# A change to a kernel

A Trainium2 kernel in raw Bass. Each change is traced through the code before it is run; then its result is given, and at the end why.

## The inputs

From the reference program:

~~~python
D_MODEL = 1024
BATCH = 1
SEQ = 1024
DEPTH = 1
D_MIX = D_MODEL
M_HEADS = 4
M_DH = 96
M_W = M_HEADS * M_DH
M_CHUNK = 64
M_CONV = 4
A_HEADS = 6
A_KV = 2
A_DH = 64
A_W = A_HEADS * A_DH
A_KVW = A_KV * A_DH
WINDOW = 128
S_HEADS = 4
S_DH = 64
S_W = S_HEADS * S_DH
S_BLOCK = 128
EPS = 1e-6
SPLITS = (M_W, M_W, M_HEADS, M_HEADS, M_W,
          A_W, A_KVW, A_KVW, A_W,
          S_W, S_W, S_W, S_W)
N_IN = int(sum(SPLITS))
OFFSETS = tuple(int(o) for o in np.cumsum(SPLITS)[:-1])
DEPTH_2 = 2
N_EVEN = (DEPTH_2 + 1) // 2
N_ODD = DEPTH_2 // 2
NSA_HEADS = 8
HEAD_DIM = 64
KV_GROUPS = 2
HEADS_PER_GROUP = NSA_HEADS // KV_GROUPS
N_BRANCH = 3
CMP_BLOCK = 32
CMP_STRIDE = 16
CMP_HIDDEN = 128
SEL_BLOCK = 64
SEL_TOPK = 8
WINDOW_2 = 512
Q_BLOCK = 128
FORCE_BONUS = 1e4
NEG = -1e30
POOL_WIDTH = D_MODEL // 2
POOL_WINDOWS = (2, 4, 8, 16)
POOL_GROUPS = len(POOL_WINDOWS)
POOL_GROUP_DIM = POOL_WIDTH // POOL_GROUPS
NSA_WIDTH = NSA_HEADS * HEAD_DIM
CONV_WIDTH = 31
def setup_inputs(seed=0):
    out = dict(first_inputs(seed))
    for name, value in second_inputs(seed + 1).items():
        if name != "x":
            out[name + "_2"] = value
    return out
def setup_inputs(seed=0):
    import zlib
    import numpy as np
    out = dict(_drawn_inputs(seed))
    spreads = {}
    factors = {'g_post': 2.948,
     'm_conv_b': 6.396,
     'm_b_i': 64.0,
     'm_norm_g': 4.623,
     'm_skip': 7.615,
     'a_sinks': 43.937,
     'cmp_pos_k_2': 29.645,
     'conv_b_pw1_2': 6.078,
     'conv_b_dw_2': 3.332,
     'conv_ln_b_2': 6.388,
     'conv_b_pw2_2': 3.951,
     'cmp_pos_v_2': 3.131}
    for name, (base, spread) in spreads.items():
        noise = np.random.default_rng([zlib.crc32(name.encode()), seed]).standard_normal(out[name].shape)
        drawn = base * np.exp(spread * noise) if base else spread * noise
        out[name] = __import__('jax').numpy.asarray(drawn.astype(out[name].dtype))
    for name, factor in factors.items():
        out[name] = (out[name] * factor).astype(out[name].dtype)
    return out
~~~

## The kernel

This version passes the check below. Parts that the changes do not touch are left out, as marked.

~~~python
import concourse.bass as bass
from concourse import mybir
from contextlib import ExitStack
F32 = mybir.dt.float32
F32R = mybir.dt.float32r
ALU = mybir.AluOpType
ACT = mybir.ActivationFunctionType
AX = mybir.AxisListType
P = 128
S = 1024
D = 1024
KC = D // P
TB = S // P
EPS = 1e-6
# ... lines 15 to 38 left out
SLOT = KC * VGW
(V_C, V_BMOD, V_GPRE, V_GPOST, V_MIX, V_FFN, V_BPW1, V_BDW, V_LNG, V_LNB, V_BPW2) = (
    0, 8, 32, 40, 48, 64, 80, 96, 104, 112, 120)
V_WDW, V_FINAL = 128, 376
V_CW, V_CB, V_NG, V_SKIP, V_PS = 384, 400, 404, 408, 412
V_POS = 416
N_COLS = 448
# ... lines 46 to 49 left out
def build(nc, x, c, w_mod, b_mod, g_pre, g_post, w_in, m_conv_w, m_conv_b, m_wq, m_wk, m_b_i, m_b_f,
# ... lines 51 to 55 left out
    with ExitStack() as ctx:
# ... lines 57 to 65 left out
        def sem(name):
            return ctx.enter_context(nc.semaphore(name))
        A_RING = 4 * KC * S
        A_SC = A_RING + 4 * 2 * SLOT
        A_SMALL = A_SC + 4 * 4 * S
        A_MAIN = A_SMALL + 4352
        A_BIG = A_MAIN + 4 * KC * S
        A_DISTS = A_BIG + 4 * FC * S
        xt = place("xt", [P, KC, S], 0)
        qt = place("qt", [P, N_H, S], 0, F32R)
        ring = place("ring", [P, 2, SLOT], A_RING)
        ring_parts = place("ring_parts", [P, 2, SLOT], A_RING, F32R)
        sc = place("sc", [P, 4, S], A_SC)
        cols = place("cols", [P, N_COLS], A_SMALL)
        ident = place("ident", [P, P], A_SMALL + 1792)
        ones = place("ones", [P, P], A_SMALL + 2304)
        stat = place("stat", [P, 16, 4], A_SMALL + 2816)
        misc = place("misc", [P, 288], A_SMALL + 3072)
        ht = place("ht", [P, KC, S], A_MAIN)
# ... lines 85 to 89 left out
        h_part = [place("h_" + part_, [P, KC, S], A_MAIN + 32768 * p_, F32R) for p_, part_ in enumerate(("high", "low"))]
        w_part = [place("w_" + part_, [P, 2, KC * GC], A_MAIN + 65536 + 16384 * p_, F32R)
                  for p_, part_ in enumerate(("high", "low"))]
        act_part = [place("act_" + part_, [P, 2, 2, S], A_MAIN + 98304 + 16384 * p_, F32R)
                    for p_, part_ in enumerate(("high", "low"))]
# ... lines 95 to 98 left out
        ps = ctx.enter_context(nc.psum_tensor("ps", [P, 4096], F32))
        def bank(b, n=1):
            return ps[:, 512 * b:512 * (b + n)]
        def part(a, shape=None, parts=P):
            n = 1
            for s_ in shape:
                n *= s_
            v = big[0:parts, a:a + n]
            if len(shape) == 2:
                return v.rearrange("p (a b) -> p a b", a=shape[0])
# ... lines 109 to 114 stand in the diff
        mz = part(9216, (M_H, S), M_D)
        cu = place("cu", [M_D, M_H, S], 0)
        mkt = place("mkt", [M_D, M_H, S], 16384)
        mk = part(5120, (TB, M_H, M_D))
        qk = part(8192, (2, M_H, M_D), M_D)
        mu = part(13312, (M_H, S + 3), M_D)
# ... lines 121 to 147 left out
        vb = part(20768, (N_G, P))
        hid = part(21024, (2, N_CMP + 1))
        hbias = part(21152, (2,))
        cdist = part(21156, (TB, N_CMP))
        force = part(21664, (TB, 16))
        imp = part(21792, (16 * 6,))
# ... lines 154 to 160 stand in the diff
        root_sum, root_col = misc[:, 272:280], misc[:, 280:288]
        w2k, w2v = misc[:, 64:192], misc[:, 192:256]
        zp = part(8192, (KC, 2, HALF))
        zc = zp[:, :, :, 0:S // 2]
        flat_sc = sc[:, :, :].rearrange("p a b -> p (a b)")
        tap_tiles = flat_sc[:, 0:3 * CONV_W * 32].rearrange("p (c t n) -> p c t n", c=3, t=CONV_W)
# ... lines 167 to 170 left out
        sum_taps = part(22144, (N_EVEN, KC))
        s = Signals()
        s.w_used = sem("w_used")
        s.par_in = sem("par_in")
        s.x_in = sem("x_in")
        s.small_in = sem("small_in")
# ... lines 177 to 186 stand in the diff
        s.rs_made = sem("rs_made")
        s.rs_wide = sem("rs_wide")
        s.sum_done = sem("sum_done")
        s.h_mul = sem("h_mul")
        s.h_hi = sem("h_hi")
        s.h_ok = sem("h_ok")
# ... lines 193 to 274 left out
        s.cmp_hid = sem("cmp_hid")
        s.cmp_h2 = sem("cmp_h2")
        s.cmp_copied = sem("cmp_copied")
        s.pool_d = sem("pool_d")
        s.pool_mm = sem("pool_mm")
        s.mean_done = sem("mean_done")
# ... lines 281 to 290 stand in the diff
        T_YM = len(tiles)
        tiles += [1] * 2
        T_OUT = len(tiles)
        tiles += [1] * 2
        T_NIN = len(tiles)
        NIN_TILES = "kv_c w1 q q w1 k v u u".split()
        tiles += [{"kv_c": 1, "w1": 1, "q": 4, "k": 2, "v": 2, "u": 1}[kind] for kind in NIN_TILES]
        T_POOL = len(tiles)
        tiles += [1]
        T_MIX = len(tiles)
        tiles += [1] * KC
        T_F = []
        T_F.append(len(tiles)); tiles += [1] * G_T
        T_PW1 = len(tiles)
        tiles += [1] * 2 * KC
        T_PW2 = len(tiles)
        tiles += [1] * KC
        T_F.append(len(tiles)); tiles += [1] * G_T
        arrives = [16 * sum(tiles[t % 2:t + 1:2]) for t in range(len(tiles))]
        SPLIT = [T_MIX <= t for t in range(len(tiles))]
        def splits(t):
            return sum(SPLIT[0:t + 1])
        def freed(t):
# ... lines 314 to 319 stand in the diff
            return [ring_parts[:, t % 2, KC * P * (1 + p_):KC * P * (2 + p_)] for p_ in range(2)]
        def slot(t, parts=P):
            return ring[0:parts, t % 2, :]
        def tile_of(t, k, n):
            return slot(t)[:, 0:k * n].rearrange("p (k n) -> p k n", k=k)
# ... lines 325 to 366 left out
        def nsa_table():
            units, banks, pieces, turns, rows = [], [0] * 4, 0, 0, 0
            for o, i in enumerate(NSA_ORDER):
                for br, kind in enumerate(("cmp", "win", "sel")):
# ... lines 371 to 408 left out
        N_PAR = 21
# ... lines 410 to 433 left out
        def _(sp):
            def load(dst, src, arrived):
                sp.dma_start(dst, src).then_inc(arrived, 16)
            for half in range(2):
                load(big[:, 4096 * half:4096 * half + 4096].rearrange("p (t d) -> p t d", d=D),
# ... lines 439 to 445 stand in the diff
            load(r0[V_GPRE:V_GPRE + 8, :], g_pre[0].rearrange("(a b) -> a b", b=P), s.par_in)
            load(r0[V_GPOST:V_GPOST + 8, :], g_post[0].rearrange("(a b) -> a b", b=P), s.par_in)
            load(r0[V_MIX:V_MIX + 16, :], mix_norm_2.rearrange("l (a b) -> (l a) b", b=P), s.par_in)
            load(r0[V_FFN:V_FFN + 16, :], ffn_norm_2.rearrange("l (a b) -> (l a) b", b=P), s.par_in)
            load(r0[V_BPW1:V_BPW1 + 16, :], conv_b_pw1_2[0].rearrange("(a b) -> a b", b=P), s.par_in)
            load(r0[V_BDW:V_BDW + 8, :], conv_b_dw_2[0].rearrange("(a b) -> a b", b=P), s.par_in)
            load(r0[V_LNG:V_LNG + 8, :], conv_ln_g_2[0].rearrange("(a b) -> a b", b=P), s.par_in)
            load(r0[V_LNB:V_LNB + 8, :], conv_ln_b_2[0].rearrange("(a b) -> a b", b=P), s.par_in)
            load(r0[V_BPW2:V_BPW2 + 8, :], conv_b_pw2_2[0].rearrange("(a b) -> a b", b=P), s.par_in)
            wdw = conv_w_dw_2[0].rearrange("t (a b) -> (t a) b", b=P)
            load(r1, wdw[0:P, :], s.par_in)
            load(r2[0:120, :], wdw[P:248, :], s.par_in)
            load(r2[120:128, :], final_norm_2.rearrange("(a b) -> a b", b=P), s.par_in)
            sp.wait_ge(s.const_ok, 1)
            load(r3[0:16, 0:96], m_conv_w[0].rearrange("t (a b) -> (t a) b", b=96), s.par_in)
            load(r3[16:20, 0:96], m_conv_b[0].rearrange("(a b) -> a b", b=96), s.par_in)
            load(r3[20:24, 0:96], m_norm_g[0].rearrange("(a b) -> a b", b=96), s.par_in)
            load(r3[24:28, 0:96], m_skip[0].rearrange("(a b) -> a b", b=96), s.par_in)
            load(r3[28:32, :], pool_scale_2[0].rearrange("(a b) -> a b", b=P), s.par_in)
            for i, pos in enumerate((cmp_pos_k_2, cmp_pos_v_2)):
                load(r4[16 * i:16 * i + 16, :], pos[0].rearrange("(i two) d -> i (two d)", two=2), s.par_in)
            load(misc[0:4, 0:1], m_b_i[0].rearrange("(h o) -> h o", o=1), s.small_in)
            load(misc[0:4, 1:2], m_b_f[0].rearrange("(h o) -> h o", o=1), s.small_in)
            load(misc[:, 2:8], a_sinks[0:1, :].to_broadcast([P, A_H]), s.small_in)
            load(w2k[:, 0:64], cmp_k_w2_2[0], s.small_in)
            load(w2k[:, 64:128], cmp_k_w2_2[0], s.small_in)
            load(w2v, cmp_v_w2_2[0], s.small_in)
# ... lines 473 to 478 stand in the diff
                w, at, pairs = tile_of(t, KC, sum(n for _, n in pieces)), 0, []
                for c0, n in pieces:
# ... lines 481 to 488 stand in the diff
            sp.wait_ge(s.mod_done, 1)
            load(qk[:, 0], m_wq[0].rearrange("h d e -> d h e"), s.qk_in)
            load(qk[:, 1], m_wk[0].rearrange("h d e -> d h e"), s.qk_in)
            joined(T_AZ, win_v, ((C_AZ, A_W),))
            joined(T_SZ, win_v, ((C_SZ, S_W),))
# ... lines 494 to 499 left out
            for i in range(2):
                t = T_YM + i
                tile(t, (slot(t, M_D)[:, 0:2048].rearrange("p (k n) -> p k n", k=4),
                         w_out[0][0:M_W, 512 * i:512 * i + 512].rearrange("(k p) n -> p k n", p=M_D)))
            for i in range(2):
                t = T_OUT + i
                tile(t, (tile_of(t, 5, 512), w_out[0][M_W:D, 512 * i:512 * i + 512].rearrange("(k p) n -> p k n", p=P)))
            done = {"w1": 0, "q": 0, "u": 0}
            for at, kind in enumerate(NIN_TILES):
# ... lines 509 to 512 left out
                elif kind == "k":
                    joined(t, nin_v, ((768, 128), (1024, 128)))
                elif kind == "v":
                    joined(t, nin_v, ((896, 128), (1152, 152)))
                elif kind == "u":
                    joined(t, nin_v, ((1304 + 256 * i, 256),))
                elif kind == "q":
# ... lines 520 to 527 left out
            tile(t, (slot(t)[:, 0:512].rearrange("p (g e) -> p g e", g=4), pool_w_2[0].rearrange("g c e -> c g e")))
# ... lines 529 to 532 left out
            def ffn_tiles(l):
# ... lines 534 to 537 left out
                for m in range(2):
                    sp.wait_ge(s.g_out, (J_MIX, J_PW2)[l] + 7 + m)
                tile(t0, (tile_of(t0, KC, GC), gv[:, :, 0:GC]))
                tile(t0 + 1, (tile_of(t0 + 1, KC, GC), uv[:, :, 0:GC]))
                with nc.sync.Fori(0, (G_N - 1) // 2) as i:
                    for r in range(2):
                        for j in range(3):
                            t = t0 + 2 + 3 * r + j
                            sp.wait_ge(s.w_split, i * 6 + (W_S[l] + t - 1 - t0))
                            dst = tile_of(t, KC, GC) if j < 2 else tile_of(t, 2, D)
                            src = ((gv, uv)[j][:, :, bass.ds(i * (2 * GC) + GC * (r + 1), GC)] if j < 2
                                   else dv[:, bass.ds(i * 4 + 2 * r, 2), :])
                            load(dst, src, w_ready[t % 2])
                t = t0 + LAST
                tile(t, (tile_of(t, 2, D), dv[:, FC - 2:FC, :]))
# ... lines 553 to 555 left out
            for i in range(KC):
                for j in range(2):
                    t = T_PW1 + 2 * i + j
                    c0 = (D if j == 0 else 0) + P * i
                    tile(t, (tile_of(t, KC, P), p1_v[:, :, c0:c0 + P]))
            for i in range(KC):
                t = T_PW2 + i
                if i < 2:
                    sp.wait_ge((s.gate_out, s.up_out)[i], N_PW + KC)
                tile(t, (tile_of(t, KC, P), p2_v[:, :, P * i:P * i + P]))
            ffn_tiles(1)
            with nc.sync.Fori(0, TB // 2) as i:
                for j in range(2):
                    sp.wait_ge(s.out_ready, i * 2 + (j + 1))
                    sp.dma_start(out[0].rearrange("(t p) d -> p t d", p=P)[:, bass.ds(i * 2 + j, 1), :],
                                 sc[:, j:j + 1, :]).then_inc(out_done[j], 16)
            for j in range(2):
                sp.wait_ge(out_done[j], 16 * TB // 2)
        @block.tensor
        def _(pe):
            mm = pe.matmul
            def need(t):
                pe.wait_ge(w_ready[t % 2], arrives[t])
# ... lines 579 to 582 left out
            def feature_chunk(j, w, kk, src, m, norm=None, between=None):
                o = group(j)
                for half in range(2):
                    if half and between is not None:
                        between()
                    for k in range(kk):
                        if norm is not None and half == 0:
                            pe.wait_ge(s.h_ok, H_OK[norm] + k + 1)
                        last = mm(o[0:m, 512 * half:512 * half + 512], w(k), src(k)[:, 512 * half:512 * half + 512],
                                  start=k == 0, stop=k == kk - 1)
                last.then_inc(s.g_out, 1)
# ... lines 594 to 608 stand in the diff
                last.then_inc(s.tr_done, 1)
            def spread(n):
                pe.wait_ge(s.rs_made, n + 1)
                for t in range(TB):
                    last = mm(ps[:, 3072 + P * t:3072 + P * t + P], root_col[:, t:t + 1].to_broadcast([P, P]), ident[:, :],
                              start=True, stop=True)
                last.then_inc(s.rs_wide, 1)
            def norm_sum(n):
                pe.wait_ge(s.sq_used, 8 * n + 8)
# ... lines 618 to 631 stand in the diff
            def wide(t, n, c0, m, count, norm=None):
                w = tile_of(t, KC, n)
                for i in range(count):
                    feature_chunk(j[0], lambda k: w[:, k, c0 + m * i:c0 + m * i + m], KC, hs, m,
                                  norm if i == 0 else None)
                    j[0] += 1
            def tokens(t, n, c0, m, per, stride):
                w = tile_of(t, KC, n)
                for i in range(TB // per):
                    o = group(j[0])
                    for b in range(per):
                        for k in range(KC):
                            last = mm(o[:, stride * b:stride * b + m], ht[:, k, P * (per * i + b):P * (per * i + b) + P],
# ... lines 645 to 647 left out
            def gates_turned():
                pe.wait_ge(g_free[0], (J_IN + 4) // 2 + 1)
                for g in range(2):
                    for t in range(TB):
                        last = pe.transpose(ps[0:4, 2048 + 1024 * g + P * t:2048 + 1024 * g + P * t + P],
                                            gi[:, t, 4 * g:4 * g + 4], ident[:, :])
                last.then_inc(s.gates_up, 1)
            def rows_turned():
                pe.wait_ge(s.rows_d, 1)
                for t in range(TB):
                    pe.transpose(ps[:, 2048 + P * t:2048 + P * t + P], sc[:, 0, P * t:P * t + P], ident[:, :])
                for h in range(M_H):
                    last = mm(ps[:, 3072 + TB * h:3072 + TB * h + TB], selr[:, h, :], mrow[:, 2, :], start=True, stop=True)
                last.then_inc(s.rowcols, 1)
            def filled(n):
# ... lines 663 to 671 left out
                last = mm(bank(6 + f % 2)[0:m, :], tile_of(t, KC, width)[:, k, m * c_:m * c_ + m],
                          ht[:, k, 512 * (f % 2):512 * (f % 2) + 512], start=k == 0, stop=k == KC - 1)
# ... lines 674 to 695 left out
            for n in range(2 * M_H):
# ... lines 697 to 702 left out
                for half in range(2):
                    last = mm(ps[0:M_D, 1024 * (n % 2) + 512 * half:1024 * (n % 2) + 512 * half + 512],
# ... lines 705 to 707 left out
            for t in range(TB):
                if t >= 2:
                    pe.wait_ge(s.ktok_copied, t - 1)
                for h in range(M_H):
                    last = mm(ps[:, 2048 + 512 * (t % 2) + M_D * h:2048 + 512 * (t % 2) + M_D * h + M_D],
# ... lines 713 to 716 left out
            for t in range(TB):
                for h in range(M_H):
                    mm(ps[:, P * h:P * h + P], mkt[:, h, P * t:P * t + P], mq[:, h, P * t:P * t + P],
                       start=True, stop=True)
                for h in range(M_H):
                    last = mm(ps[:, 512 + P * h:512 + P * h + P], selr[:, h, :], sc[0:4, 1, P * t:P * t + P],
# ... lines 723 to 728 left out
                for h in range(M_H):
                    mm(ps[:, 2048 + 97 * h:2048 + 97 * h + 97], mq[:, h, P * t:P * t + P], ct[:, h, :],
                       start=True, stop=True)
                for h in range(M_H):
                    mm(ps[0:M_D, 1024 + 97 * h:1024 + 97 * h + 97], mk[:, t, h, :], mv[:, t, h, :],
# ... lines 734 to 736 left out
                for h in range(M_H):
                    last = mm(ps[:, 2560 + 97 * h:2560 + 97 * h + 97], sc[:, 3 * (t % 2), P * h:P * h + P],
# ... lines 739 to 979 left out
            def split_mm(o, part_, w, rows, start, stop):
                return mm(o, w, rows, start=start and part_ == 0, stop=stop and part_ == 2)
            def gates_and_ups(l, i, group_, norm=None):
                q = 3 * group_ - 1 if group_ else 0
                n = N_F[l] + 2 * group_
                for kind in range(2):
# ... lines 986 to 995 left out
                    for k, m, half in order:
                        if norm is not None and kind == 0 and m + half == 0:
                            pe.wait_ge(s.h_ok, H_OK[norm] + k + 1)
                        for p_, (wp_, rp_) in enumerate(PASSES):
# ... lines 1000 to 1003 left out
            def downs(l, i, group_, after):
# ... lines 1005 to 1009 left out
                for c_ in range(KC):
# ... lines 1011 to 1014 left out
                    for half in range(2):
                        for k in range(2):
                            for p_, (wp_, rp_) in enumerate(PASSES):
# ... lines 1018 to 1034 left out
            def tap_sums(c_, parity):
                n = PE_CONV[c_]
                for t in range(CONV_W):
                    plane, m = (t + parity) % 2, (t + parity) // 2
                    for i in range(4):
                        rows = slice(32 * i, 32 * i + 32)
                        j_ = t % 4
                        last = mm(bank(4 * parity + i)[32 * j_:32 * j_ + 32, :], tap_tiles[rows, c_, t, :],
                                  zp[rows, n, plane, m:m + 512], start=t < 4, stop=t >= CONV_W - 4)
                last.then_inc(s.conv_out, 1)
            def fold(c_, parity):
                pe.wait_ge(s.conv_taken, 2 * c_ + 2 - parity)
                for i in range(4):
                    last = mm(bank(4 * parity)[32 * i:32 * i + 32, :], stacked, quarter_sums[4 * parity + i],
# ... lines 1049 to 1051 left out
            for c_, n in enumerate(PE_CONV):
# ... lines 1053 to 1062 left out
            for k in range(KC):
# ... lines 1064 to 1067 left out
                for half in range(2):
                    last = mm(bank(2 + half), ones[:, :], zc[:, k, half, :], start=k == 0, stop=k == KC - 1)
# ... lines 1070 to 1080 left out
            for t in range(TB):
                if t >= 2:
                    pe.wait_ge(s.out_ready, t - 1)
                for k in range(KC):
                    last = pe.transpose(ps[:, 1024 * (t % 2) + P * k:1024 * (t % 2) + P * k + P],
                                        ht[:, k, P * t:P * t + P], ident[:, :])
                last.then_inc(s.ft_done, 1)
        @block.scalar
        def _(a):
            f = a.activation
            chained = [0]
            def chain(ins):
# ... lines 1093 to 1100 stand in the diff
                f(sc[:, k % 2, :], src[:, k, :], ACT.Square).then_inc(s.sq_ready, 1)
            def root(n, eps=EPS):
# ... lines 1103 to 1112 stand in the diff
                a.wait_ge(s.h_mul, k + 1)
                f(ht[:, k, :], ht[:, k, :], ACT.Identity, bias=misc[:, 16 + k:17 + k]).then_inc(s.h_ok, 1)
            def copy_out(j, jobs):
                for outs, m, per, stride, pieces, funcs, scale in jobs:
                    a.wait_ge(s.g_out, j + 1)
                    src = bank(2 * (j % 2), 2)[0:m, :]
                    for i, (o, func) in enumerate(zip(outs, funcs)):
# ... lines 1120 to 1129 left out
            a.dma_start(x_kept, xt[:, :, :]).then_inc(s.x_spilled, 16)
            w8 = A_D ** -0.5
            cp = lambda o, fn=ACT.Copy, sc_=1.0, m=P: ([o], m, 0, 0, None, [fn], sc_)
            def silu(h):
                a.wait_ge(s.conv_done, h + 1)
                f(cu[:, h, :], cu[:, h, :], ACT.Silu, bias=cols[0:M_D, V_CB + h:V_CB + h + 1]).then_inc(s.cu_ok, 1)
            copied = [0]
            def fill_copies(upto):
                while copied[0] < upto // 8:
# ... lines 1139 to 1141 left out
                    f(o, bank(6 + n % 2)[0:m, :], ACT.Copy).then_inc(s.fill_free, 1)
# ... lines 1143 to 1145 left out
            copy_out(J_IN + 1, [([mv[:, 2 * i:2 * i + 2, :, 0:M_D], gi[:, 2 * i:2 * i + 2, :]], P, 2, 512,
                                 [(0, M_W), (M_W, VGW)], [ACT.Copy] * 2, 1.0) for i in range(4)])
# ... lines 1148 to 1163 left out
            for n in range(2 * M_H):
                a.wait_ge(s.qk_done, n + 1)
                dst = mq[:, n, :] if n < M_H else mkt[:, n - M_H, :]
                f(dst, ps[0:M_D, 1024 * (n % 2):1024 * (n % 2) + 1024], ACT.Copy,
# ... lines 1168 to 1170 left out
            for t in range(TB):
# ... lines 1172 to 1180 left out
                f(intra, ps[:, 2560:2560 + 388], ACT.Copy).then_inc(s.mintra, 1)
# ... lines 1182 to 1184 left out
            for h in range(M_H):
                ins = f(mz[:, h, :], mz[:, h, :], ACT.Silu)
            ins.then_inc(s.mz_ok, 1)
            for h in range(M_H):
                f(cu[:, h, :], cu[:, h, :], ACT.Copy, scale=cols[0:M_D, V_SKIP + h:V_SKIP + h + 1])
# ... lines 1190 to 1193 left out
            for z, count in ((az, 3), (sz, 2)):
                for i in range(count):
                    f(z[:, i, :], z[:, i, :], ACT.Silu)
# ... lines 1197 to 1200 left out
            jobs += [([av[:, 2 * i:2 * i + 2, :], sv[:, 2 * i:2 * i + 2, :]], P, 2, 512, [(0, A_KVW), (A_KVW, A_W)],
                      [ACT.Copy] * 2, 1.0) for i in range(4)]
            assert copy_out(J_ATT, jobs) == J_OUT
            stage(a, "attention_in")
            def copy_pt(n, un):
# ... lines 1206 to 1210 left out
                f(sc[0:e, 2 + n % 2, 0:P * blocks], ps[0:e, 2048:2048 + P * blocks], ACT.Copy).then_inc(s.pt_copied, 1)
            def soft_attention(units, n0):
                N = len(units)
                for i in range(N + LAG):
                    if i < N:
# ... lines 1216 to 1219 left out
                        f(r[:, 3:4], misc[:, 2 + un.h:3 + un.h], ACT.Exp, bias=r[:, 0:1])
# ... lines 1221 to 1223 left out
                    for f_ in range(YM_AT(i) // M_H, YM_AT(i + 1) // M_H):
                        a.wait_ge(s.ym_out, f_ + 1)
                        f(ht[:, f_ // 2, 512 * (f_ % 2):512 * (f_ % 2) + 512], bank(2 + f_ % 2), ACT.Copy)\
# ... lines 1227 to 1244 left out
            f(ht[:, KC - 1, 512:1024], bank(3), ACT.Copy).then_inc(s.ym_copied, 1)
# ... lines 1246 to 1248 left out
            a.dma_start(xt[:, :, :], x_kept).then_inc(s.x_back, 16)
# ... lines 1250 to 1258 left out
            a.dma_start(x_kept, xt[:, :, :]).then_inc(s.x_spilled, 16)
            root(2)
            stage(a, "x_1")
            def queries(j, i):
# ... lines 1263 to 1266 left out
                f(qt[0:64, i, :], src[0:64, :], ACT.Copy, scale=N_D ** -0.5 / n_slope(i)).then_inc(s.q_high, 1)
                f(qt[64:128, 4 + i, :], src[64:128, :], ACT.Copy, scale=N_D ** -0.5 / n_slope(i + 4)).then_inc(s.q_high, 1)
# ... lines 1269 to 1314 left out
            def n_copies(un):
                for m, (_, blocks) in enumerate(un.pieces):
# ... lines 1317 to 1320 left out
                    f(pt[:, 512 * (p_ % 4):512 * (p_ % 4) + P * blocks],
                      ps[:, 2048 + 512 * (t % 2):2048 + 512 * (t % 2) + P * blocks], ACT.Copy).then_inc(s.n_copied, 1)
            for step in range(N_NSA + 6):
                if step < N_NSA:
                    n_exps(nsa_units[step])
                if step == N_NSA:
                    a.dma_start(xt[:, :, :], x_kept).then_inc(s.x_back, 16)
                if 0 <= step - 2 < N_NSA:
                    n_copies(nsa_units[step - 2])
                if step - 6 in nsa_last:
# ... lines 1331 to 1333 left out
                    f(no[:, :, P * NSA_ORDER[i]:P * NSA_ORDER[i] + P],
                      bank(4 + t % 2).rearrange("p (c t) -> p c t", c=4), ACT.Copy).then_inc(s.n_copied, 1)
            stage(a, "mixer_attended")
            def high(t):
                a.wait_ge(w_ready[t % 2], arrives[t])
                f(parts_of(t)[0], raw_of(t), ACT.Copy).then_inc(s.w_hi, 1)
            def norm_high(norm, k):
                a.wait_ge(s.h_mul, H_MUL[norm] + k + 1)
                f(h_part[0][:, k, :], sc[:, k % 2, :], ACT.Copy).then_inc(s.h_hi, 1)
            for k in range(4):
                f(h_part[0][:, k, :], no[:, k, :], ACT.Copy).then_inc(s.m_hi, 1)
            for g in range(4):
                a.wait_ge(s.pool_mm, g + 1)
                f(h_part[0][:, 4 + g, :], ps[:, 2048 + 1024 * (g % 2):3072 + 1024 * (g % 2)], ACT.Copy,
                  scale=cols[:, V_PS + g:V_PS + g + 1]).then_inc(s.m_hi, 1)
            a.wait_ge(s.m_ok, 8)
            stage(a, "mixer_turned")
            def product_squares(n, t0, j0):
                for k in range(KC):
# ... lines 1353 to 1357 left out
                    square(n, k, xt)
                root(n)
# ... lines 1360 to 1363 left out
            def gates(l, i, group_):
                for m in range(2):
# ... lines 1366 to 1369 left out
                    f(sc[:, m, :], bank(2 * m, 2), ACT.Silu).then_inc(s.gate_free, 1)
            def ffn(l, norm):
# ... lines 1372 to 1377 left out
                for k in range(KC):
                    a.wait_ge(s.down_free, N_DOWN[l] + 8 * (G_N - 1) + k + 1)
                    square(norm + 1, k, xt)
                root(norm + 1)
            a.nop().then_inc(s.gate_free, 1)
# ... lines 1383 to 1389 left out
            for n in range(KC):
# ... lines 1391 to 1394 left out
                f(sg, bank(0, 2), ACT.Sigmoid, bias=cols[:, V_BPW1 + 8 + n:V_BPW1 + 9 + n]).then_inc(s.gate_free, 1)
# ... lines 1396 to 1398 left out
            for c_, n in enumerate(PE_CONV):
                for turn, parity in enumerate((1, 0)):
# ... lines 1401 to 1403 left out
                    for i in range(4):
                        last = f(quarter_sums[4 * parity + i], bank(4 * parity + i), ACT.Copy)
                    last.then_inc(s.conv_taken, 1)
                for turn, parity in enumerate((1, 0)):
                    a.wait_ge(s.fold_out, 2 * c_ + turn + 1)
                    f(zc[:, n, parity, :], bank(4 * parity), ACT.Identity,
                      bias=cols[:, V_BDW + n:V_BDW + n + 1]).then_inc(s.zc_ok_pe, 1)
            stage(a, "convolved")
            planes = lambda row: row.rearrange("p (two m) -> p two m", two=2)
            for k in range(KC):
                a.wait_ge(s.xc_done, k + 1)
                if k >= 2:
                    a.wait_ge(s.sq_used, 8 * 5 + k - 1)
                f(planes(sc[:, k % 2, :]), zc[:, k], ACT.Square).then_inc(s.sq_ready, 1)
            high(T_PW2)
            high(T_PW2 + 1)
            root(5, LN_EPS)
            for k in range(KC):
                a.wait_ge(s.h_mul, H_MUL[5] + k + 1)
                shift, gain = cols[:, V_LNB + k:V_LNB + k + 1], cols[:, V_LNG + k:V_LNG + k + 1]
                f(planes(h_part[0][:, k, :]), zc[:, k], ACT.Silu, bias=shift, scale=gain)
                if k >= 2:
                    a.wait_ge(s.h_ok, H_OK[5] + k - 1)
                f(planes(sc[:, k % 2, :]), zc[:, k], ACT.Silu, bias=shift, scale=gain).then_inc(s.h_hi, 1)
# ... lines 1428 to 1432 left out
            for t in range(TB):
# ... lines 1434 to 1436 left out
                f(sc[:, t % 2, :], bank(2 * (t % 2), 2), ACT.Copy).then_inc(s.out_ready, 1)
        @block.vector
        def _(v):
            tt, ts, stt = v.tensor_tensor, v.tensor_scalar, v.scalar_tensor_tensor
            mul, add, sub, mx = ALU.mult, ALU.add, ALU.subtract, ALU.max
            chained = [0]
            def chain(ins):
                chained[0] += 1
                ins.then_inc(s.dve_chain, 1)
                v.wait_ge(s.dve_chain, chained[0])
# ... lines 1447 to 1450 left out
            v.nop().then_inc(s.up_free, 1)
            for _ in range(KC):
                v.nop().then_inc(s.down_free, 1)
            def sum_square(n, k):
                if k == 0:
                    return
                v.wait_ge(s.sq_ready, 8 * n + k + 1)
                if k == 1:
                    tt(sc[:, 2, :], sc[:, 0, :], sc[:, 1, :], add).then_inc(s.sq_used, 2)
                else:
                    v.wait_ge(s.sq_used, 8 * n + k)
                    tt(sc[:, 2, :], sc[:, 2, :], sc[:, k % 2, :], add).then_inc(s.sq_used, 1)
            def added_and_squared(n, put):
                for k in range(KC + 1):
                    if k < KC:
# ... lines 1466 to 1501 stand in the diff
            def convolved(h):
                jm = J_IN + (h + 4 if h else 0)
                v.wait_ge(g_free[jm % 2], jm // 2 + 1)
                w = lambda t: cols[0:M_D, V_CW + 4 * t + h:V_CW + 4 * t + h + 1]
                chain(ts(cu[:, h, :], mu[:, h, 0:S], w(0), None, mul))
                for t in range(1, M_CONV):
                    ins = stt(cu[:, h, :], mu[:, h, t:t + S], w(t), cu[:, h, :], mul, add)
# ... lines 1509 to 1520 left out
            ts(hr(0), ps[0:4, 2048:3072], misc[0:4, 0:1], None, add)
            ts(hr(1), ps[0:4, 3072:4096], misc[0:4, 1:2], None, add).then_inc(s.rows_a, 1)
            v.wait_ge(s.rows_b, 1)
            chain(stt(hr(3), hr(1), 0.0, hr(2), ALU.min, sub))
# ... lines 1525 to 1545 left out
            for t in range(TB):
# ... lines 1547 to 1555 left out
                for h in range(M_H):
                    stt(ct[:, h, :], ct[:, h, :], car[0:M_D, h, t:t + 1], ps[0:M_D, 1024 + 97 * h:1121 + 97 * h], mul, add)
                v.wait_ge(s.mintra, t + 1)
                for h in range(M_H):
                    last = stt(mv[:, t, h, :], ps[:, 2048 + 97 * h:2145 + 97 * h], rc[:, t, 32 + h:33 + h],
# ... lines 1561 to 1567 left out
            chain(stt(f0, hn[:, :, M_D], -1.0, hn[:, :, M_D], mul, mx))
            chain(tt(m0, m0, rc[:, :, 64:68], mx))
            chain(v.reciprocal(f1, f0))
# ... lines 1571 to 1573 left out
            v.tensor_reduce(f2, sqs, AX.X, add).then_inc(s.ms_sum, 1)
            v.wait_ge(s.ms_root, 1)
            chain(v.reciprocal(f1, f3))
            tt(hn[:, :, 0:M_D], hn[:, :, 0:M_D], over(f1), mul).then_inc(s.ht_ready, 1)
            v.wait_ge(s.mz_ok, 1)
            for n in range(2 * M_H):
# ... lines 1580 to 1583 left out
                stt(tmp, ps[0:M_D, 2048 + 512 * (n % 2):2560 + 512 * (n % 2)], cols[0:M_D, V_NG + h:V_NG + h + 1],
# ... lines 1585 to 1594 left out
            def divided(n, un):
# ... lines 1596 to 1599 left out
                chain(v.reciprocal(r[:, 2:3], r[:, 1:2]))
                ts(row, row, r[:, 2:3], None, mul).then_inc(s.e_done, 1)
            def selection(i, g):
# ... lines 1603 to 1605 left out
                chain(v.tensor_reduce(i0, pp[:, 4:68].rearrange("p (j n) -> p j n", n=4)[:, :, 0:3], AX.X, add))
                chain(tt(i1, pp[:, 7:68:4], pp[:, 3:64:4], add))
                chain(stt(i0, i1, 0.5, i0, mul, add))
# ... lines 1609 to 1611 left out
                chain(ts(rep, rep, -2e38, NEG, ALU.is_gt, mul))
# ... lines 1613 to 1654 left out
            def second_parts(k):
                j = J_OUT + k
                v.wait_ge(s.g_out, j + 1)
                tt(ht[:, k, :], bank(2 * (j % 2), 2), ht[:, k, :], add).then_inc(g_free[j % 2], 1)
# ... lines 1659 to 1662 left out
            def first_added(k):
                chain(stt(ht[:, k, :], ht[:, k, :], misc[:, 48 + k:49 + k], bank(6, 2), mul, mul))
                tt(xt[:, k, :], xt[:, k, :], ht[:, k, :], add).then_inc(s.x_add, 1)
# ... lines 1666 to 1746 left out
            def n_outs(un):
# ... lines 1748 to 1756 left out
                else:
# ... lines 1758 to 1764 left out
                    if un.kind == "sel" and un.g == 1:
                        v.wait_ge(s.o_taken, 6 * un.o + 6)
                        v.nop().then_inc(s.o_made, 1)
# ... lines 1768 to 1781 left out
            for g in range(4):
                v.wait_ge(s.m_hi, 5 + g)
                stt(h_part[1][:, 4 + g, :], ps[:, 2048 + 1024 * (g % 2):3072 + 1024 * (g % 2)],
                    cols[:, V_PS + g:V_PS + g + 1], h_part[0][:, 4 + g, :].bitcast(F32), mul, sub).then_inc(s.m_ok, 1)
# ... lines 1786 to 1804 left out
            def split_tile(l, i, q):
                t = T_F[l] + q
                v.wait_ge(w_ready[t % 2], i * 48 + arrives[t])
# ... lines 1808 to 1823 left out
            def add_down(l, i, group_, k):
                v.wait_ge(s.down_out, i * 16 + (N_DOWN[l] - 8 + 8 * group_ + k + 1))
                v.wait_ge(s.down_free, i * 16 + (N_DOWN[l] + 8 * (group_ - 1) + k + 1))
                tt(xt[:, k, :], bank(2 * (k % 4), 2), xt[:, k, :], add).then_inc(s.down_free, 1)
# ... lines 1828 to 1848 left out
            def ffn(l, norm, gain):
# ... lines 1850 to 1864 left out
                added_and_squared(norm + 1, lambda k: add_down(l, 0, G_N - 1, k))
                root(norm + 1)
# ... lines 1867 to 1872 left out
            pair = cols[:, V_WDW:V_WDW + 16 * N_ODD].rearrange("p (m two n) -> p m two n", two=2, n=KC)
            tt(sum_taps[:, 0:N_ODD, :], pair[:, :, 0, :], pair[:, :, 1, :], add)
            v.tensor_copy(sum_taps[:, N_ODD, :], cols[:, V_WDW + 16 * N_ODD:V_WDW + 16 * N_ODD + KC])
            chain(v.tensor_reduce(stacked, ident[:, :].rearrange("p (i b) -> p b i", i=4), AX.X, add))
            for c_, n in enumerate(PE_CONV):
                ins = tt(tap_tiles[:, c_], stacked.unsqueeze(1).to_broadcast([P, CONV_W, 32]),
                         cols[:, V_WDW + n:V_WDW + 8 * CONV_W:8].unsqueeze(2).to_broadcast([P, CONV_W, 32]), mul)
# ... lines 1880 to 1882 left out
            tap = lambda t, n: cols[:, V_WDW + 8 * t + n:V_WDW + 8 * t + n + 1]
            def gated(n):
# ... lines 1885 to 1887 left out
                stt(halves, bank(2, 2).rearrange("p (m two) -> p m two", two=2), cols[:, V_BPW1 + n:V_BPW1 + n + 1],
# ... lines 1889 to 1894 left out
            def convolve(n, steps):
# ... lines 1896 to 1898 left out
                for t in steps:
                    if t == 0:
                        chain(differences(n, later))
                        chain(ts(acc, odd[:, 0:512], sum_taps[:, 0, n:n + 1], cols[:, V_BDW + n:V_BDW + n + 1], mul, add))
                    elif t < N_EVEN:
                        chain(stt(acc, odd[:, t:t + 512], sum_taps[:, t, n:n + 1], acc, mul, add))
                    elif t == N_EVEN:
                        chain(stt(other_, later[:, 0:512], tap(1, n), acc, mul, add))
                        paired(stt(acc, even[:, 1:513], tap(2, n), acc, mul, add))
                    else:
                        m = t - N_EVEN
                        e = (m + 1) % N_EVEN
                        if m < N_ODD:
                            paired(stt(other_ if m < N_ODD - 1 else out[:, 1, :], later[:, m:m + 512], tap(2 * m + 1, n),
                                       other_, mul, add))
                        ins = stt(acc if m < N_EVEN - 1 else out[:, 0, :], even[:, e:e + 512], tap(2 * e, n), acc, mul, add)
# ... lines 1915 to 1935 left out
            added_and_squared(5, lambda k: stt(zc[:, k], planes(bank(2, 2)), -1.0 / D, zc[:, k], mul, add)
# ... lines 1937 to 1939 left out
            root(5)
# ... lines 1941 to 1948 left out
            def put_biased(k, src):
                back = xt[:, k, :].rearrange("p (m two) -> p two m", two=2)
                return stt(back, src.rearrange("p (two m) -> p two m", two=2), cols[:, V_BPW2 + k:V_BPW2 + k + 1], back,
# ... lines 1952 to 1956 left out
            scaled(xt, V_FINAL, ht)
        @block.gpsimd
        def _(g):
            chained = [0]
            def chain(ins):
                chained[0] += 1
                ins.then_inc(s.pool_chain, 1)
                g.wait_ge(s.pool_chain, chained[0])
# ... lines 1965 to 1971 stand in the diff
            dist = ht[:, 0, 0:256]
            chain(g.iota(dist, [[-1, 256]], base=P, channel_multiplier=1, allow_small_or_imprecise_dtypes=True))
            for h in range(A_H):
                o = swa_bias[:, 256 * h:256 * h + 256]
                chain(g.tensor_scalar(o, dist, -a_slope(h), 0.0, ALU.mult, ALU.add))
# ... lines 1977 to 1988 left out
            for i, un in enumerate(stick_units):
# ... lines 1990 to 2016 left out
            ta = ht[:, 0:2, :].rearrange("p a b -> p (a b)")
            tb = flat_ht[:, 1056:2096]
            chain(g.memset(ta[:, 0:16], 0.0))
            chain(g.memset(tb[:, 0:16], 0.0))
            for gi_ in range(4):
# ... lines 2022 to 2028 left out
                tw = misc[:, 256:256 + w]
# ... lines 2030 to 2033 left out
            g.nop().then_inc(s.pool_d, 1)
# ... lines 2035 to 2042 left out
_INS = ["x", "c", "w_mod", "b_mod", "g_pre", "g_post", "w_in", "m_conv_w", "m_conv_b", "m_wq", "m_wk", "m_b_i", "m_b_f",
# ... lines 2044 to 2047 left out
_OUTS = [((1, S, D), "float32")]
def kernel(**inputs):
# ... lines 2050 to 2059 left out
    for i, (shape, dtype) in enumerate(_OUTS):
# ... lines 2061 to 2065 left out
~~~

## The check

Each version is built for the chip and then run in the instruction-level simulator with its race detector on. The run must end, and the outputs must be finite and agree with the reference within bounds. A version can fail by a data race, a semaphore race, a deadlock, NaN or inf, wrong values, a read of memory that it has not written, or a refusal by the build. The simulator fills memory that was never written with NaN and refuses most reads of bytes that still belong to an earlier tile.

## Change 1, to the kernel above

~~~diff
--- before.py
+++ after.py
@@ -109,6 +109,9 @@
             if len(shape) == 3:
                 return v.rearrange("p (a b c) -> p a b c", a=shape[0], b=shape[1])
             return v
+        flat_ht = ht[:, :, :].rearrange("p a b -> p (a b)")
+        mod_at = [ring[:, 0, 0:3 * D], ring[:, 1, 0:3 * D], flat_ht[:, 4096:4096 + 3 * D], flat_ht[:, 1024:1024 + 3 * D],
+                  ring[:, 0, 0:3 * D], ring[:, 1, 0:3 * D], flat_ht[:, 4096:4096 + 3 * D], part(3136, (3 * D,))]
         mod_sum = part(KC * D, (3 * D,))
         az = part(0, (3, S))
         sz = part(3072, (2, S))
@@ -154,7 +157,6 @@
         psum_p = part(21888, (2, 68))
         pw_rc = part(22024, (16,))
         den = part(22040, (4, 4))
-        flat_ht = ht[:, :, :].rearrange("p a b -> p (a b)")
         crow = flat_ht[:, 2112:2624].rearrange("p (g n) -> p g n", g=2)
         oacc = flat_ht[:, 2624:3648].rearrange("p (i n) -> p i n", i=2)
         pt = sc[:, 2:4, :].rearrange("p a b -> p (a b)")
@@ -177,10 +179,12 @@
         s.const_ok = sem("const_ok")
         s.stage_end = sem("stage_end")
         s.tr_done = sem("tr_done")
-        s.tr_free = sem("tr_free")
         s.cols_ok = sem("cols_ok")
         s.c_act = sem("c_act")
         s.mod_done = sem("mod_done")
+        s.par_up = sem("par_up")
+        s.mod_used = sem("mod_used")
+        s.mod_read = sem("mod_read")
         s.sq_ready = sem("sq_ready")
         s.sq_used = sem("sq_used")
         s.rs_ready = sem("rs_ready")
@@ -281,10 +285,11 @@
         s.xc_done = sem("xc_done")
         s.ft_done = sem("ft_done")
         s.out_ready = sem("out_ready")
+        mod_in = [sem("mod_in%d" % i) for i in range(5)]
         w_ready = [sem("w_ready0"), sem("w_ready1")]
         g_free = [sem("g_free0"), sem("g_free1")]
         out_done = [sem("out_done0"), sem("out_done1")]
-        tiles = [1] * 8
+        tiles = []
         T_IN = len(tiles)
         T_MVG, T_MU, T_MZ, T_AZ, T_SZ, T_AQ, T_AK, T_SQ, T_AV = range(T_IN, T_IN + 9)
         tiles += [1, 1, 1, 1, 1, 6, 2, 1, 2]
@@ -314,6 +319,8 @@
             if SPLIT[t - 2]:
                 return s.w_split, splits(t - 2)
             return s.w_used, t - 1 - splits(t - 2)
+        def mod_arrived(k):
+            return (mod_in[4], 16) if k == 7 else (mod_in[k % 4], 16 * (k // 4 + 1))
         def raw_of(t):
             return ring[:, t % 2, 0:KC * P]
         def parts_of(t):
@@ -439,7 +446,7 @@
                      x[0].rearrange("(t p) d -> p t d", p=P)[:, 4 * half:4 * half + 4, :], s.x_in)
             def rows(v, n, w=P):
                 return v.rearrange("(a b) -> a b", b=w)
-            pr = sc[:, 0:1, :].rearrange("p a b -> p (a b)")
+            pr = sc[:, 3:4, :].rearrange("p a b -> p (a b)")
             r0, r1, r2, r3, r4 = (pr[:, P * i:P * i + P] for i in range(5))
             load(r0[V_C:V_C + 8, :], c[0].rearrange("(a b) -> a b", b=P), s.par_in)
             load(r0[V_BMOD:V_BMOD + 24, :], b_mod[0].rearrange("(a b) -> a b", b=P), s.par_in)
@@ -473,6 +480,8 @@
             def tile(t, *pairs):
                 if t >= 2:
                     sp.wait_ge(*freed(t))
+                else:
+                    sp.wait_ge(*((s.mod_used, 5), (s.mod_read, 1))[t])
                 for dst, src in pairs:
                     load(dst, src, w_ready[t % 2])
             def joined(t, src, pieces):
@@ -481,8 +490,12 @@
                     pairs.append((w[:, :, at:at + n], src[:, :, c0:c0 + n]))
                     at += n
                 tile(t, *pairs)
-            for k in range(8):
-                tile(k, (slot(k)[:, 0:3 * D], w_mod[0][k * P:(k + 1) * P, :]))
+            for k in range(KC):
+                if k == 7:
+                    sp.wait_ge(s.tr_done, KC)
+                elif k >= 4:
+                    sp.wait_ge(s.mod_used, k - 3)
+                load(mod_at[k], w_mod[0][k * P:(k + 1) * P, :], mod_arrived(k)[0])
             joined(T_MVG, win_v, ((C_MVG, VGW),))
             joined(T_MU, win_v, ((C_MU, M_W),))
             joined(T_MZ, win_v, ((C_MZ, M_W),))
@@ -594,15 +607,16 @@
             def used():
                 pe.drain().then_inc(s.w_used, 1)
             pe.wait_ge(s.const_ok, 2)
-            pe.wait_ge(s.par_in, 16 * N_PAR)
-            for i, (n, o) in enumerate(((128, 0), (128, 128), (128, 256), (32, V_CW), (32, V_POS))):
-                last = pe.transpose(ps[:, o:o + n], sc[0:n, 0, P * i:P * i + P], ident[0:n, 0:n])
-            last.then_inc(s.tr_done, 1)
             pe.wait_ge(s.x_in, 32)
             for k in range(KC):
                 b = 2 + 2 * (k % 2)
                 if k >= 2:
-                    pe.wait_ge(s.tr_free, k - 1)
+                    pe.wait_ge(s.sq_ready, k - 1)
+                if k == 3:
+                    pe.wait_ge(s.par_in, 16 * N_PAR)
+                    for i, (n, o) in enumerate(((128, 0), (128, 128), (128, 256), (32, V_CW), (32, V_POS))):
+                        last = pe.transpose(ps[:, o:o + n], sc[0:n, 3, P * i:P * i + P], ident[0:n, 0:n])
+                    last.then_inc(s.par_up, 1)
                 for t in range(TB):
                     last = pe.transpose(ps[:, 512 * b + P * t:512 * b + P * t + P],
                                         big[:, D * t + P * k:D * t + P * k + P], ident[:, :])
@@ -618,14 +632,17 @@
                 for t in range(TB):
                     last = mm(ps[:, 3072 + t:3073 + t], sc[:, 2, P * t:P * t + P], ones[:, 0:1], start=True, stop=True)
                 last.then_inc(s.sum_done, 1)
-                if n:
-                    spread(n)
+                spread(n)
             norm_sum(0)
-            pe.wait_ge(s.w_used, KC)
+            pe.wait_ge(s.mod_used, 5)
             for n in range(24):
-                last = mm(ps[:, 512 + n:513 + n], mod_sum[:, P * n:P * n + P], ones[:, 0:1], start=True, stop=True)
-            last.then_inc(s.mod_done, 1)
-            spread(0)
+                mm(ps[:, 512 + n:513 + n], mod_sum[:, P * n:P * n + P], ones[:, 0:1], start=True, stop=True)
+            for k in range(5, KC):
+                pe.wait_ge(*mod_arrived(k))
+                for n in range(24):
+                    o = 512 + 24 * (k - 4) + n
+                    last = mm(ps[:, o:o + 1], mod_at[k][:, P * n:P * n + P], misc[:, 8 + k:9 + k], start=True, stop=True)
+                last.then_inc((s.mod_read, s.mod_done)[k == KC - 1], 1)
             stage(pe, "loaded")
             hs = lambda k: ht[:, k, :]
             j = [J_IN]
@@ -1093,8 +1110,6 @@
                 chained[0] += 1
                 ins.then_inc(s.act_chain, 1)
                 a.wait_ge(s.act_chain, chained[0])
-            a.wait_ge(s.cols_ok, 1)
-            f(misc[:, 8:16], cols[:, V_C:V_C + 8], ACT.Silu).then_inc(s.c_act, 1)
             def square(n, k, src):
                 if 8 * n + k >= 2:
                     a.wait_ge(s.sq_used, 8 * n + k - 1)
@@ -1103,10 +1118,15 @@
                 a.wait_ge(s.sum_done, n + 1)
                 f(root_sum, ps[:, 3072:3072 + TB], ACT.Sqrt, bias=eps, scale=1.0 / D).then_inc(s.rs_ready, 1)
             for k in range(KC):
-                a.wait_ge(s.tr_free, k + 1)
-                if k == 0:
-                    a.wait_ge(s.tr_done, 1)
-                square(0, k, xt)
+                b = 2 + 2 * (k % 2)
+                a.wait_ge(s.tr_done, k + 1)
+                f(xt[:, k, :], bank(b, 2), ACT.Copy)
+                if k >= 2:
+                    a.wait_ge(s.sq_used, k - 1)
+                f(sc[:, k % 2, :], bank(b, 2), ACT.Square).then_inc(s.sq_ready, 1)
+                if k == 3:
+                    a.wait_ge(s.cols_ok, 1)
+                    f(misc[:, 8:16], cols[:, V_C:V_C + 8], ACT.Silu).then_inc(s.c_act, 1)
             root(0)
             stage(a, "loaded")
             for k in range(KC):
@@ -1466,36 +1486,39 @@
                         put(k)
                     if k >= 1:
                         sum_square(n, k - 1)
-            v.wait_ge(s.tr_done, 1)
-            v.tensor_copy(cols[:, :], ps[:, 0:N_COLS]).then_inc(s.cols_ok, 1)
-            def turned(k):
-                v.wait_ge(s.tr_done, k + 2)
-                v.tensor_copy(xt[:, k, :], bank(2 + 2 * (k % 2), 2)).then_inc(s.tr_free, 1)
-            added_and_squared(0, turned)
-            v.wait_ge(s.cols_ok, 1)
-            v.wait_ge(s.small_in, 96)
-            v.wait_ge(s.c_act, 1)
-            for k in range(KC):
-                v.wait_ge(w_ready[k % 2], arrives[k])
-                w = slot(k)[:, 0:3 * D]
-                if k == 0:
-                    ts(mod_sum, w, misc[:, 8:9], None, mul).then_inc(s.w_used, 1)
-                else:
-                    v.wait_ge(s.w_used, k)
-                    stt(mod_sum, w, misc[:, 8 + k:9 + k], mod_sum, mul, add).then_inc(s.w_used, 1)
-            v.tensor_scalar(misc[:, 56:62], misc[:, 2:8], -1.0, None, mul)
-            v.wait_ge(s.mod_done, 1)
-            chain(tt(misc[:, 16:40], ps[:, 512:536], cols[:, V_BMOD:V_BMOD + 24], add))
-            stt(misc[:, 40:48], misc[:, 24:32], 1.0, cols[:, V_GPRE:V_GPRE + 8], add, mul)
-            tt(misc[:, 48:56], misc[:, 32:40], cols[:, V_GPOST:V_GPOST + 8], mul)
             def root(n):
                 v.wait_ge(s.rs_ready, n + 1)
                 v.reciprocal(root_col, root_sum).then_inc(s.rs_made, 1)
                 v.wait_ge(s.rs_wide, n + 1)
+            v.wait_ge(s.par_up, 1)
+            v.tensor_copy(cols[:, :], ps[:, 0:N_COLS]).then_inc(s.cols_ok, 1)
+            def weighed(k):
+                v.wait_ge(*mod_arrived(k))
+                if k == 0:
+                    v.wait_ge(s.c_act, 1)
+                    ts(mod_sum, mod_at[k], misc[:, 8:9], None, mul).then_inc(s.mod_used, 1)
+                else:
+                    v.wait_ge(s.mod_used, k)
+                    stt(mod_sum, mod_at[k], misc[:, 8 + k:9 + k], mod_sum, mul, add).then_inc(s.mod_used, 1)
+            for k in range(KC):
+                sum_square(0, k)
+                if k in (3, 5):
+                    weighed(k // 2 - 1)
+            weighed(2)
+            root(0)
+            weighed(3)
+            weighed(4)
+            v.wait_ge(s.cols_ok, 1)
+            v.wait_ge(s.small_in, 96)
+            v.tensor_scalar(misc[:, 56:62], misc[:, 2:8], -1.0, None, mul)
+            v.wait_ge(s.mod_done, 1)
+            chain(v.tensor_reduce(misc[:, 16:40], ps[:, 512:608].rearrange("p (j n) -> p n j", j=4), AX.X, add))
+            chain(tt(misc[:, 16:40], misc[:, 16:40], cols[:, V_BMOD:V_BMOD + 24], add))
+            stt(misc[:, 40:48], misc[:, 24:32], 1.0, cols[:, V_GPRE:V_GPRE + 8], add, mul)
+            tt(misc[:, 48:56], misc[:, 32:40], cols[:, V_GPOST:V_GPOST + 8], mul)
             def scaled(src, g0, dst, gains=cols, made=s.h_ok):
                 for k in range(KC):
                     stt(dst[:, k, :], src[:, k, :], gains[:, g0 + k:g0 + k + 1], bank(6, 2), mul, mul).then_inc(made, 1)
-            root(0)
             stage(v, "loaded")
             scaled(xt, 40, ht, misc, s.h_mul)
             v.wait_ge(s.x_spilled, 16)
@@ -1965,7 +1988,7 @@
             def select(o, pattern, op, fill, base, mult):
                 return g.affine_select(out=o, in_=o, pattern=pattern, compare_op=op, fill=fill, base=base,
                                        channel_multiplier=mult)
-            g.memset(sc[:, 0, 384:512], 0.0).then_inc(s.const_ok, 1)
+            g.memset(sc[:, 3, 384:512], 0.0).then_inc(s.const_ok, 1)
             g.memset(ones[:, :], 1.0)
             chain(g.memset(ident[:, :], 0.0))
             select(ident[:, :], [[-1, P]], ALU.not_equal, 1.0, 0, 1).then_inc(s.const_ok, 1)
~~~

### Trace

1. The diff, hunk by hunk.
 - `flat_ht` moves up. `mod_at` names eight 3072-float homes: ring slots 0 and 1, two `ht` ranges, one `big` range.
 - `tr_free` goes. `par_up`, `mod_used`, `mod_read` and five `mod_in` come.
 - `tiles = []`, so `T_IN` is 0 instead of 8. `mod_arrived` is added.
 - The parameter rows move from `sc` row 0 to row 3, with their memset.
 - `tile` gains waits for t = 0 and 1. The `w_mod` loads get their own loop.
 - PE: parameter transposes move into k == 3. `spread(0)` follows `norm_sum(0)`. Blocks 5..7 of `w_mod` become matmuls into `ps[:, 536:608]`.
 - ACT takes over the copy into `xt`, squares straight from PSUM, and does the Silu of `c` after k == 3.
 - DVE: `weighed(0..4)` is interleaved with `sum_square`, `root(0)` comes earlier, and a `tensor_reduce` over 96 PSUM columns is added.

2. Layout of `mod_at`. Entries 2 and 6 are `flat_ht[4096:7168]`, entry 3 is `[1024:4096]`, and entry 7 is `big[3136:6208]`. `ht` has 8192 floats, so the ranges fit and are disjoint. The ring slices use the same 3072 width as the old `slot(k)[:, 0:3 * D]`. GpSimd's printed early write is `ht[:, 0, 0:256]`, below 1024. Lines 1977 to 1988 of GpSimd are left out, so any further scratch there is not visible. `mod_sum` is `big[8192:11264]`, clear of both x (0:8192) and entry 7.

3. Load ordering. Could a home be overwritten while still read?
 - k=4 (ring 0) waits `mod_used` 1, so block 0 is consumed.
 - k=5 (ring 1) waits 2, and k=6 (`ht`, over entry 2) waits 3. Both match.
 - k=7 waits `tr_done` 8. That semaphore is now incremented only once per k in the PE loop, so 8 means that every transpose reading `big` is complete.
 No home is reused early.

4. DMA semaphores. The Trainium skill's DMA page warns that two DMAs in flight on one semaphore can satisfy a wait meant for the first. `mod_in[0]` serves k=0 at 16 and k=4 at 32, but k=4 is issued only after `mod_used` 1, which follows the wait for 16. `mod_in[1]` and `mod_in[2]` repeat this with 2 and 3. `mod_in[3]` and `mod_in[4]` serve one load each. No wait can be met by the wrong DMA.

5. Ring hand-over. Tile 0 waits `(s.mod_used, 5)`: block 4 in ring 0 is read. Tile 1 waits `(s.mod_read, 1)`: `(s.mod_read, s.mod_done)[k == KC - 1]` gives `mod_read` at k=5, the matmuls reading ring 1, then again at k=6, and `mod_done` at k=7. Tile 2 waits `w_used` ≥ 2 - 1 - 0 = 1, and DVE no longer adds to `w_used`, so that is PE's first `used()`. Dropping eight tiles keeps the parity, and `arrives` restarts at 16 on fresh `w_ready` counters. The loop's `i * 48 + arrives[t]` stays relative.

6. Deadlock question at k == 3, by hand.
 - PE k=0 and 1 run freely. k=2 waits `sq_ready` 1 and k=3 waits 2.
 - ACT's squares 0 and 1 need no `sq_used`. PE reaches `par_in` (issued by SP before any blocking `w_mod` wait), then gives `par_up`.
 - DVE copies `cols`. `sum_square(0,1)` lifts `sq_used` to 2, which frees ACT k=2 (needs 1) and k=3 (needs 2).
 - ACT then waits `cols_ok`, already given, and raises `c_act`. DVE's `weighed(0)` follows `sum_square(0,3)`, whose needs are `sq_ready` 4 and `sq_used` 3.
 - Middle trip k=5: `weighed(1)`, since 5 // 2 - 1 = 1. SP's k=5 load can then go.
 - Last: `sum_square(0,7)` brings `sq_used` to 2 + 6 = 8, which is `norm_sum(0)`'s wait.
 - DVE `weighed(2)`, then `root(0)`: PE gives `sum_done`, ACT `rs_ready`, DVE `rs_made`, PE `rs_wide`. PE's wait for `mod_used` 5 comes after that, and DVE supplies 4 and 5 after `root(0)`.
 There is no cycle.

7. SP's part of the same question. It waits `tr_done` 8, `mod_used` 5, then `mod_read` 1. PE's k=5, 6 and 7 loads are all issued before the tile waits. SP's later `mod_done` wait guards `qk` over `mod_sum`, and PE's reads of `mod_sum` precede that increment.

8. PSUM reuse in the turn loop. ACT reads `bank(b, 2)` twice, and only the Square increments. PE k reuses banks of k-2 after `sq_ready` k-1, for instance k=7 after 6, which is the square of k=5. The skill's PSUM page gives ScalarE a strict FIFO queue, so the earlier Copy is over before the Square completes. Banks 2..5 carry x, bank 0 the parameters, bank 1 modulation, banks 6 and 7 the norm. DVE's `cols` copy touches bank 0 only, so it meets no PE write.

9. Removed DVE writer of `xt`. DVE later reads `xt` in `scaled`; it has waited `sq_ready` 8, after each ACT copy. ACT's spill DMA follows its wait on `sum_done`, which descends from the eighth square through DVE and PE, so all of `xt` has landed.

10. Row 3 of `sc`. `pr`, the memset `sc[:, 3, 384:512]` and `sc[0:n, 3, P * i:...]` agree. Columns 96:128 of `r3` come from the memset, and `const_ok` 1 still orders it before the DMAs. Squares and sums use rows 0, 1 and 2, so nothing overlaps before stage "loaded".

11. The new matmuls. Are values and operands right? `mod_at[k][:, P*n:P*n+P]` is [128,128] fp32 stationary and `misc[:, 8+k:9+k]` is [128,1] moving, giving the sum over rows of w times silu(c). The columns for k=5, 6, 7 start at 536, 560 and 584, ending at 607. Each is a lone `start=True` product; clearing bits leaves data, as the skill's PSUM page says, so earlier columns survive. The reduce views 96 as (j=4, n=24) and sums j, which is blocks 0..4 plus 5, 6 and 7. PE sees `misc[:, 8:16]` through `mod_used`, since DVE waited on `c_act` first.

12. DVE tail. The reduce reads one PSUM input and writes SBUF, is chained, then the bias add is chained before `misc[:, 24:32]` is read. `small_in` 96 still precedes the read of `misc[:, 2:8]`. `spread(0)` leaves banks 6 and 7 untouched until `scaled`, because the modulation matmuls write bank 1.

13. Weighing. No fault appears in the printed lines. The riskiest new access is the load of block 7 over x in `big`, closed by `sp.wait_ge(s.tr_done, KC)`; the `ht` homes come next, with unseen GpSimd lines as the residual doubt. The forecast is that the check is passed.

Verdict before the run: it passes the check (chance of passing: 87 in 100).

### Result

The version passed the check. It also gave the right result on a Trainium2 chip.

## Why change 1 passed

A near version failed with a data race:

~~~text
PsumBankConflict: PSUM bank conflict (core 0): PE WRITE(ps) and the earlier Activation READ(ps) both use PSUM bank 2, partitions 0-31, and nothing orders them: the earlier instruction is Activation instruction #2 and engine PE is only synchronized with Activation instructions through #0.
Prior Instruction I-10012 : ACT Activation out=[dt.float32@sc_53_set:[[4096, 128], [1, 1024]]] in=[dt.float32@ps_set+1024:[[4096, 128], [1, 1024]], 0, 1, 0] func=ActivationFunctionType.Square  update:S[sq_ready]++1
[cut]
~~~

From that version to this one (the hunks that bear on the fault; 4 others are left out):

~~~diff
--- before.py
+++ after.py
@@ -180,5 +180,4 @@
         s.stage_end = sem("stage_end")
         s.tr_done = sem("tr_done")
-        s.tr_free = sem("tr_free")
         s.cols_ok = sem("cols_ok")
         s.c_act = sem("c_act")
@@ -611,5 +612,5 @@
                 b = 2 + 2 * (k % 2)
                 if k >= 2:
-                    pe.wait_ge(s.tr_free, k - 1)
+                    pe.wait_ge(s.sq_ready, k - 1)
                 if k == 3:
                     pe.wait_ge(s.par_in, 16 * N_PAR)
@@ -632,15 +633,14 @@
                     last = mm(ps[:, 3072 + t:3073 + t], sc[:, 2, P * t:P * t + P], ones[:, 0:1], start=True, stop=True)
                 last.then_inc(s.sum_done, 1)
-                if n:
-                    spread(n)
+                spread(n)
             norm_sum(0)
             pe.wait_ge(s.mod_used, 5)
             for n in range(24):
-                mm(ps[:, 512 + n:513 + n], mod_sum[:, P * n:P * n + P], ones[:, 0:1], start=True, stop=False)
+                mm(ps[:, 512 + n:513 + n], mod_sum[:, P * n:P * n + P], ones[:, 0:1], start=True, stop=True)
             for k in range(5, KC):
-                pe.wait_ge(mod_in[k % 4], 16 * (k // 4 + 1))
+                pe.wait_ge(*mod_arrived(k))
                 for n in range(24):
-                    last = mm(ps[:, 512 + n:513 + n], mod_at[k][:, P * n:P * n + P], misc[:, 8 + k:9 + k],
-                              start=False, stop=k == KC - 1)
+                    o = 512 + 24 * (k - 4) + n
+                    last = mm(ps[:, o:o + 1], mod_at[k][:, P * n:P * n + P], misc[:, 8 + k:9 + k], start=True, stop=True)
                 last.then_inc((s.mod_read, s.mod_done)[k == KC - 1], 1)
             stage(pe, "loaded")
@@ -1125,5 +1125,4 @@
                     a.wait_ge(s.sq_used, k - 1)
                 f(sc[:, k % 2, :], bank(b, 2), ACT.Square).then_inc(s.sq_ready, 1)
-                a.nop().then_inc(s.tr_free, 1)
                 if k == 3:
                     a.wait_ge(s.cols_ok, 1)
@@ -1514,5 +1513,6 @@
             v.tensor_scalar(misc[:, 56:62], misc[:, 2:8], -1.0, None, mul)
             v.wait_ge(s.mod_done, 1)
-            chain(tt(misc[:, 16:40], ps[:, 512:536], cols[:, V_BMOD:V_BMOD + 24], add))
+            chain(v.tensor_reduce(misc[:, 16:40], ps[:, 512:608].rearrange("p (j n) -> p n j", j=4), AX.X, add))
+            chain(tt(misc[:, 16:40], misc[:, 16:40], cols[:, V_BMOD:V_BMOD + 24], add))
             stt(misc[:, 40:48], misc[:, 24:32], 1.0, cols[:, V_GPRE:V_GPRE + 8], add, mul)
             tt(misc[:, 48:56], misc[:, 32:40], cols[:, V_GPOST:V_GPOST + 8], mul)
~~~

The easiest break is in PE's turn loop. Banks 2 to 5 are reused every second `k`, while ACT now reads each pair twice (Copy, then Square). What holds is `pe.wait_ge(s.sq_ready, k - 1)`: the increment sits on the Square itself. At k = 2 PE waits for 1, the Square of k = 0, the last reader of banks 2 and 3.

The near version waited on `s.tr_free`, raised by `a.nop().then_inc(s.tr_free, 1)` after the Square. The deciding rule, from the Trainium skill's PSUM page, is that a nop runs on the sequencer and can increment while earlier engine instructions are in flight. The message agrees: a PE write and the ACT Square on `ps_set+1024`, bank 2, were unordered, though the nop followed in program order. The instruction of k = 0 is likely the one named, as #2.

The same step also changed the modulation sums. With `start=True` on each of 24 columns of bank 1 and `start=False` after, each start would clear the bank's written bits. By the same page, the k = 5 matmuls would then overwrite columns 512 to 534 and drop `mod_sum`'s share (not run to that point). This version gives `mod_sum` (blocks 0 to 4) and each of blocks 5 to 7 its own columns, all `start=True, stop=True`, and adds them with `tensor_reduce`.

The trace in hindsight. Step 8 decided it: it puts PE's reuse behind the Square's own increment, and its example holds (k = 7 waits for 6, the Square of k = 5). It did not say that an increment on a nop behind the Square, with no wait or drain between, would not do. Step 11 closes the written-bits risk with columns starting at 536, 560 and 584, ending at 607.

Step 10 is false in part: "Columns 96:128 of r3 come from the memset". `load(r3[28:32, :], ...)` fills all 128 columns of rows 28 to 31; of the 32 rows that are transposed, the memset is the source only for rows 0 to 27 there. Nothing follows from it. Step 1 is loose in saying that `weighed(0..4)` is interleaved with `sum_square`: only `weighed(0)` and `weighed(1)` are, and the other three come after the last `sum_square`, as step 6 has it.

Step 2 left GpSimd's unprinted early lines open; the pass settles that for the check, and the chip run gave a right result.

To carry over. When a PSUM bank's release moves to another engine, check that the increment is attached to the last instruction reading the bank, to a later compute instruction of that engine or to a drain, not to a nop behind it with no wait or drain between. When column sums share a bank, check what each `start=True` clears before a later `start=False`.
